# A change to a kernel

A Trainium2 kernel in raw Bass. Each change is traced through the code before it is run; then its result is given, and at the end why.

## The inputs

From the reference program:

~~~python
D_MODEL = 1024
BATCH = 1
SEQ = 256
DEPTH = 1
GRID_W = 64
N_MEM = 256
EPS = 1e-6
ATT_HEADS = 8
ATT_KV_HEADS = 2
ATT_HEAD_DIM = 64
ATT_WIDTH = ATT_HEADS * ATT_HEAD_DIM
KV_WIDTH = ATT_KV_HEADS * ATT_HEAD_DIM
ROPE_THETA = 10000.0
Q_BLOCK = 128
SGU_GROUPS = 4
SGU_WIDTH = 512
SGU_GROUP_CH = SGU_WIDTH // SGU_GROUPS
SGU_CHUNK = 128
IN_COLS = ATT_WIDTH + 2 * KV_WIDTH + 2 * SGU_WIDTH + 2 * D_MODEL
X_HEADS = 4
X_HEAD_DIM = 128
X_WIDTH = X_HEADS * X_HEAD_DIM
N_GROUPS = 4
EXPERTS_PER_GROUP = 4
N_EXPERTS = N_GROUPS * EXPERTS_PER_GROUP
TOP_K = 2
D_EXPERT = 512
DEPTH_2 = 2
N_MIXERS = 4
HEADS_PER_GROUP = 4
GROUP_WIDTH = D_MODEL // N_MIXERS
HD = GROUP_WIDTH // HEADS_PER_GROUP
MIX_WIDTH = N_MIXERS * GROUP_WIDTH
NSA_HEADS = HEADS_PER_GROUP
NSA_CMP_LEN = 32
NSA_CMP_STRIDE = 16
NSA_CMP_HIDDEN = 4 * HD
NSA_SEL_LEN = 64
NSA_TOPK = 16
NSA_WINDOW = 512
DIFF_HEADS = HEADS_PER_GROUP
DIFF_QK_DIM = HD // 2
DIFF_V_DIM = HD
GLA_HEADS = HEADS_PER_GROUP
HG_DK = HD
def setup_inputs(seed=0):
    out = dict(first_inputs(seed))
    for name, value in second_inputs(seed + 1).items():
        if name != "x":
            out[name + "_2"] = value
    return out
def setup_inputs(seed=0):
    import zlib
    import numpy as np
    out = dict(_drawn_inputs(seed))
    spreads = {}
    factors = {'nsa_qk_gain_2': 3.591,
     'diff_qk_gain_2': 3.562,
     'gla_norm_2': 2.947,
     'hgrn_norm_2': 3.634,
     'ple_norm_2': 19.249,
     'diff_lambda_2': 2.776,
     'diff_norm_2': 4.055}
    for name, (base, spread) in spreads.items():
        noise = np.random.default_rng([zlib.crc32(name.encode()), seed]).standard_normal(out[name].shape)
        drawn = base * np.exp(spread * noise) if base else spread * noise
        out[name] = __import__('jax').numpy.asarray(drawn.astype(out[name].dtype))
    for name, factor in factors.items():
        out[name] = (out[name] * factor).astype(out[name].dtype)
    return out
~~~

## The kernel

This version passes the check below. Parts that the changes do not touch are left out, as marked.

~~~python
from contextlib import ExitStack, contextmanager
import math
import numpy as np
import concourse.bass as bass
from concourse import mybir
F32 = mybir.dt.float32
F32R = mybir.dt.float32r
ALU = mybir.AluOpType
ACT = mybir.ActivationFunctionType
AXX = mybir.AxisListType.X
P = 128
SEQ = 256
HALVES = SEQ // P
D = 1024
KT = D // P
EPS = 1e-6
BANK = 512
# ... lines 18 to 22 left out
N_EXP1, N_EXP2 = 16, 8
D_FF = 3584
FF = 512
FF_STEPS = D_FF // FF
LAYERS = 2
MH = 4
DIFF_QK = 32
GLA_DK = 32
GLA_RANK = 16
GLA_TAU = 16.0
PLE = 256
CMP_LEN, CMP_STRIDE = 32, 16
# ... lines 35 to 40 stand in the diff
           ga=(1792, 1024), gb=(2816, 1024))
IN1_COLS = 3840
IN2_SIZES = dict(nq=256, kc=64, vc=64, ks=64, vs=64, kw=64, vw=64, ng=12, dq=256, dk=256, dv=256,
                 gq=128, gk=128, gv=256, glr=16, gog=256, rq=256, rf=256, ri=256, rog=256)
# ... lines 45 to 49 left out
def shape_constants():
    cols, parts = {}, []
    def put(name, a):
        a = np.asarray(a, np.float32).reshape(P, -1)
        cols[name] = (sum(x.shape[1] for x in parts), a.shape[1])
        parts.append(a)
# ... lines 56 to 73 left out
    put("gate_sums", np.stack(sums, 1))
    put("gate_cross", np.stack([t > i, t <= i], 1))
    j = t
    pairs_of = [((j // (2 * s)) == (i // (2 * s))) & ((j % (2 * s)) < s) & ((i % (2 * s)) >= s) for s in LEVELS]
    put("level_mask", np.stack([*pairs_of, i == j], 1))
# ... lines 79 to 84 stand in the diff
    def __init__(self, sem):
        self.sem, self.total, self.base = sem, 0, 0
    def inc(self, ins, by=1):
        ins.then_inc(self.sem, by)
        self.total += by
        return ins
    def at(self, k):
        return self.base + k
class Piece:
    def __init__(self, n, src, a, width):
        self.n, self.src, self.a, self.width = n, src, a, width
        self.early = False
class WeightStream:
    RAW, FINE, AHEAD = 12, 4, 2
    def __init__(self):
        self.items, self.count = [], 0
    def add(self, src, a, width):
        self.items.append(Piece(self.count, src, a, width))
        self.count += 1
def fused_layers(nc, A, consts_dram, const_cols, out):
    ctx = ExitStack()
    with ctx:
        build(nc, ctx, A, consts_dram, const_cols, out)
def build(nc, ctx, A, consts_dram, const_cols, out):
    def sb(name, shape, stack=ctx, dtype=F32):
        return stack.enter_context(nc.sbuf_tensor(name, shape, dtype))
    serial = [0]
    def tmp(stack, name, shape, dtype=F32):
        serial[0] += 1
        return sb(f"{name}_{serial[0]}", shape, stack, dtype)
    def tmp_split(stack, name, shape):
        return tmp(stack, name + "_hi", shape, F32R), tmp(stack, name + "_lo", shape, F32R)
    signals = {}
    def S(name):
        if name not in signals:
            signals[name] = Signal(ctx.enter_context(nc.semaphore(name)))
        return signals[name]
    @contextmanager
    def stage():
        for s in signals.values():
            s.base = s.total
        with nc.Block() as block:
            yield block
    v, sc, pe = nc.vector, nc.scalar, nc.tensor
    ring = sb("ring", [P, WeightStream.RAW, 1024])
    ring_hi = sb("ring_hi", [P, WeightStream.FINE, 1024], dtype=F32R)
    ring_lo = sb("ring_lo", [P, WeightStream.FINE, 1024], dtype=F32R)
    x = sb("x", [P, HALVES, D])
    xT = (sb("xT_hi", [P, KT, SEQ], dtype=F32R),
          sb("xT_lo", [P, KT, SEQ], dtype=F32R))
    consts = sb("consts", [P, consts_dram.shape[1]])
    def const(name):
        a, w = const_cols[name]
        return consts[:, a:a + w]
    ident = const("ident")
    eps = const("eps")
    psum = ctx.enter_context(nc.psum_tensor("psum", [P, 8 * BANK], F32))
    def bank(b, n=1):
        return psum[:, b * BANK:(b + n) * BANK]
# ... lines 144 to 158 left out
    g_mix, g_cross, g_mem, g_moe = (col_param("c_" + n, A[n][0]) for n in ("g_mix", "g_cross", "g_mem", "g_moe"))
# ... lines 160 to 172 left out
    def stream_matrix(w):
        k, n = w.shape
        for c in range(0, n, FF):
            width = min(FF, n - c)
# ... lines 177 to 183 left out
    class Experts:
# ... lines 185 to 194 left out
        def src(self, k, cur, prev):
# ... lines 196 to 205 left out
        def iterations(self, e, body):
            E, C = self.E, self.C
            def step(ex, c, last=False):
                return (ex, c, isinstance(c, int) and c == 0, last or (isinstance(c, int) and c == C - 1))
# ... lines 210 to 250 left out
    RAW, FINE = ws.RAW, ws.FINE
    params_loaded = S("params_loaded")
    arrived = [ctx.enter_context(nc.semaphore(f"piece_in_raw_slot{s}")) for s in range(RAW)]
    hi_ready, lo_ready, used = (ctx.enter_context(nc.semaphore(n)) for n in
# ... lines 255 to 257 left out
    def raw_view(buf, slots, num, a, width):
        w = buf[:, num[0] % slots, :].rearrange("p (a n) -> p a n", a=a)
        return w if width * a == 1024 else w[:, :, 0:width]
# ... lines 261 to 268 left out
    def make_hi(e, num, a=2, width=FF):
        e.wait_ge(arrived[num[0] % RAW], num[1] * 16 + 16 * (num[0] // RAW + 1))
        if not (isinstance(num[1], int) and num[0] + 12 * num[1] < FINE):
            e.wait_ge(used, count_after(num, 1 - FINE))
        sc.activation(raw_view(ring_hi, FINE, num, a, width), raw_view(ring, RAW, num, a, width), ACT.Copy) \
            .then_inc(hi_ready, 1)
    def make_lo(e, num, a=2, width=FF):
        e.wait_ge(hi_ready, count_after(num))
        v.tensor_tensor(raw_view(ring_lo, FINE, num, a, width), raw_view(ring, RAW, num, a, width),
                        raw_view(ring_hi, FINE, num, a, width).bitcast(F32), ALU.subtract).then_inc(lo_ready, 1)
    def make_his(e, pcs):
        for p in pcs:
            make_hi(e, (p.n, 0), p.a, p.width)
    def make_los(e, pcs):
        for p in pcs:
            make_lo(e, (p.n, 0), p.a, p.width)
# ... lines 285 to 307 left out
    def sync_stage(block, loads=()):
        @block.sync
        def _(sp):
            for dst, src in loads:
                params_loaded.inc(sp.dma_start(dst, src), 16)
            issue_loads(sp)
            if loads:
                sp.wait_ge(params_loaded.sem, params_loaded.total)
    def transposes(jobs, width, dst, scale=None):
# ... lines 317 to 323 left out
            def _(e):
                for g, group in enumerate(groups):
                    for m, n in enumerate(group):
                        last = pe.transpose(psum[0:width, g * BANK + m * P:g * BANK + (m + 1) * P], jobs[n], ident)
                    done.inc(last)
# ... lines 329 to 365 left out
        def _(e):
            for h in range(HALVES):
                sq.inc(sc.activation(junk[:, h, :], src[:, h, :], ACT.Square, accum_out=ss[:, h:h + 1]))
            e.wait_ge(sq.sem, sq.at(HALVES))
            rms_done.inc(sc.activation(rms, ss, ACT.Sqrt, scale=1.0 / D, bias=eps))
    def flat(pair):
        return tuple(t[:].rearrange("p k n -> p (k n)") for t in pair)
    def normed_T(src, gain, dst, xn=None):
# ... lines 374 to 383 left out
                def _(e):
                    e.wait_ge(rms_done.sem, rms_done.at(1))
                    dve.inc(v.reciprocal(rinv[:], rms[:]))
                    e.wait_ge(dve.sem, dve.total)
                    for h in range(HALVES):
                        dve.inc(v.tensor_scalar(xn[:, h, :], src[:, h, :], rinv[:, h:h + 1], None, ALU.mult))
# ... lines 390 to 456 left out
            def _(e):
                make_his(e, to_split)
            @block.vector
            def _(e):
                make_los(e, to_split)
                e.wait_ge(used, got[-1].n + 1)
                copied.inc(v.tensor_copy(dst[:], psum[:, 0:4 * BANK].rearrange("p (j n) -> p j n", j=4)[:, :, 0:SEQ]))
    def last_bc(ap, n):
        return ap.unsqueeze(len(ap.shape)).to_broadcast([*ap.shape, n])
    def row_bc(ap, groups):
        for _ in groups:
            ap = ap.unsqueeze(1)
        return ap.to_broadcast([P, *groups, ap.shape[-1]])
# ... lines 470 to 493 left out
                def _(e):
                    for i, (_, _, _, d) in enumerate(items):
                        e.wait_ge(sums.sem, sums.at(i + 1))
                        roots.inc(sc.activation(rt[i][:], ss[i][:], ACT.Sqrt, scale=1.0 / d, bias=eps))
    def attend(jobs, scale):
# ... lines 499 to 512 left out
        with ExitStack() as st:
# ... lines 514 to 516 left out
            E_, PT_, O_ = ([tmp(st, n, shape) for _ in range(2)] for n, shape in (
                ("E", [P, nh * tiles * P]), ("PT", [P, nh * tiles, P]), ("O", [P, nh * dv])))
# ... lines 519 to 626 left out
        silu, hidden, hid_hi, hid, y_out = (S(n + tag) for n in (
            "silu_ready", "hidden_made", "hidden_hi_ready", "hidden_ready", "expert_output_added"))
        counted = (silu, hidden, hid_hi, hid, y_out)
# ... lines 630 to 738 left out
        first = [to_take.pop(0) for _ in range(8)]
        group = to_take.pop(0)
        group.early = sum(p.early for p in first)
        for _ in range(4):
            last = to_take.pop(0)
        taken[0] = last.n + 1
        group.next = take_early()
# ... lines 746 to 752 left out
    def make_dispatch(to, ex):
        col = 1 + ex if isinstance(ex, int) else bass.ds(ex + 1, 1)
        col = slice(col, col + 1) if isinstance(ex, int) else col
        for h in range(HALVES):
            last = v.tensor_scalar(to[:, h, :], const("iota"), place[:, h, col], chosen[:, h, col],
                                   ALU.is_equal, ALU.mult)
        return last
    gathered_psum = psum[:, 5 * BANK:7 * BANK].rearrange("p (k s) -> p k s", k=KT)
    def sparse_experts(group, xn, tag):
# ... lines 762 to 765 left out
        (silu, rows_done, hT_t, hT_hi, hT_lo, next_p, gathered, xg_hi_ok, xg_ok,
         ret_p, ret_t, ret_ok, y_hi_ok, y_ok, scattered, added) = (
            ctx.enter_context(nc.semaphore(n + tag)) for n in names)
        E, C = group.E, group.C
        end = group.n0 + 12 * group.steps
        def gathers(cur):
            return cur and cur[3] and not (C > 1 and isinstance(cur[0], int) and cur[0] == E - 1)
        def used_before(i):
            return end if i is None else count_after(group.number(0, i), 0)
        def programs(st):
            s_g, rows = tmp(st, "silu_g", [P, FF]), tmp(st, "hidden_rows", [P, FF])
            h_hi, h_lo = tmp_split(st, "hT", [P, 4, P])
            xg_hi, xg_lo = tmp_split(st, "xg", [P, KT, P])
            disp, ret = tmp(st, "dispatch", [P, HALVES, P]), tmp(st, "return_p", [P, HALVES, P])
            retT = tmp(st, "return_pT", [P, HALVES, P], F32R)
            y_hi, y_lo = tmp_split(st, "y", [P, D])
            Y = bank(3, 2)
            def first_gather():
# ... lines 784 to 787 left out
                    def _(e):
                        e.wait_ge(d.sem, d.at(1))
                        g.inc(gather_rows(xn, disp))
                    @block.vector
                    def _(e):
                        d.inc(make_dispatch(disp, 0))
                        e.wait_ge(h.sem, h.at(1))
                        l.inc(v.tensor_tensor(xg_lo[:], gathered_psum, xg_hi[:].bitcast(F32), ALU.subtract))
                    @block.scalar
                    def _(e):
                        e.wait_ge(g.sem, g.at(1))
                        h.inc(sc.activation(xg_hi[:], gathered_psum, ACT.Copy))
            def tensor(e):
                def gate_or_up(part, qs, i):
# ... lines 802 to 810 left out
                def body(i, cur, prev, done):
                    if cur:
                        if cur[2] and not (isinstance(cur[0], int) and cur[0] == 0):
                            e.wait_ge(xg_ok, cur[0])
                        if prev:
                            e.wait_ge(silu, i)
# ... lines 817 to 822 left out
                    if done is not None:
# ... lines 824 to 826 left out
                        last.then_inc(ret_t, 1)
                    if cur:
                        gate_or_up(1, range(2), i)
                    if done is not None:
                        e.wait_ge(ret_ok, done + 2)
                        e.wait_ge(y_ok, done + 2)
                        for h in range(HALVES):
                            for c in range(2):
                                to = bank((5 if h == 0 else 3) + c)
# ... lines 836 to 838 left out
                            last.then_inc(scattered, 1)
                    if cur:
                        gate_or_up(1, range(2, 4), i)
                        if gathers(cur):
                            e.wait_ge(next_p, cur[0] + 1)
                            if C > 1:
                                e.wait_ge(added, cur[0] * 2 + 2)
                            elif done is not None:
                                e.wait_ge(added, done * 2 + 3)
                            gather_rows(xn, disp).then_inc(gathered, 1)
                    if prev:
                        e.wait_ge(hT_lo, i)
                        if done is not None:
                            e.wait_ge(added, done * 2 + 4)
                        for j in range(4):
                            num = group.number(8 + j, i, cur)
                            e.wait_ge(lo_ready, count_after(num))
# ... lines 856 to 860 left out
                            last.then_inc(used, 1)
                group.iterations(e, body)
            def scalar(e):
                def body(i, cur, prev, done):
# ... lines 865 to 867 left out
                    if done is not None:
                        e.wait_ge(used, used_before(i))
                        sc.activation(y_hi[:], Y, ACT.Copy).then_inc(y_hi_ok, 1)
                    if cur:
                        for k in range(4, 8):
                            make_hi(e, group.number(k, i))
                        e.wait_ge(used, count_after(group.number(3, i)))
                        if prev:
                            e.wait_ge(rows_done, i)
                        sc.activation(s_g[:], bank(0), ACT.Silu).then_inc(silu, 1)
                    if prev:
                        e.wait_ge(hT_t, i)
                        sc.activation(h_hi[:].rearrange("p j s -> p (j s)"), bank(2), ACT.Copy).then_inc(hT_hi, 1)
                    if done is not None:
                        e.wait_ge(ret_t, done + 2)
                        sc.activation(retT[:].rearrange("p h t -> p (h t)"), bank(7)[:, 0:SEQ], ACT.Copy).then_inc(ret_ok, 1)
# ... lines 884 to 886 left out
                    if gathers(cur):
                        e.wait_ge(used, count_after(group.number(7, i)))
                        e.wait_ge(gathered, cur[0] + 1)
                        sc.activation(xg_hi[:], gathered_psum, ACT.Copy).then_inc(xg_hi_ok, 1)
# ... lines 891 to 893 left out
            def vector(e):
                def body(i, cur, prev, done):
                    if done is not None:
                        make_dispatch(ret, done).then_inc(ret_p, 1)
# ... lines 898 to 900 left out
                    if done is not None:
                        e.wait_ge(y_hi_ok, done + 2)
                        v.tensor_tensor(y_lo[:], Y, y_hi[:].bitcast(F32), ALU.subtract).then_inc(y_ok, 1)
# ... lines 904 to 906 left out
                    if gathers(cur):
                        then_registers(e)
                        make_dispatch(disp, cur[0] + 1).then_inc(next_p, 1)
                    if prev:
                        e.wait_ge(hT_hi, i)
                        v.tensor_tensor(h_lo[:].rearrange("p j s -> p (j s)"), bank(2),
                                        h_hi[:].rearrange("p j s -> p (j s)").bitcast(F32), ALU.subtract).then_inc(hT_lo, 1)
                        for k in (8, 9):
                            make_lo(e, group.number(k, i, cur), 1, 1024)
                    if done is not None:
                        col = slice(done + 1, done + 2) if isinstance(done, int) else bass.ds(done + 1, 1)
                        for h in range(HALVES):
                            e.wait_ge(scattered, done * 2 + 3 + h)
                            then_registers(e)
                            b = 5 if h == 0 else 3
                            v.scalar_tensor_tensor(out=x[:, h, :], in0=bank(b, 2), scalar=comb[:, h, col],
                                                   in1=x[:, h, :], op0=ALU.mult, op1=ALU.add).then_inc(added, 1)
                            e.wait_ge(added, done * 2 + 3 + h)
# ... lines 925 to 927 left out
                    if cur:
                        e.wait_ge(used, count_after(group.number(7, i)))
                        e.wait_ge(silu, 1 if isinstance(i, int) and i == 0 else i + 1)
                        v.tensor_tensor(rows[:], s_g[:], bank(1), ALU.mult).then_inc(rows_done, 1)
                    if gathers(cur):
                        e.wait_ge(xg_hi_ok, cur[0] + 1)
                        v.tensor_tensor(xg_lo[:], gathered_psum, xg_hi[:].bitcast(F32), ALU.subtract).then_inc(xg_ok, 1)
                    if i is None:
                        make_los(e, group.next)
                    then_registers(e)
# ... lines 938 to 960 stand in the diff
                @block.tensor
                def _(e):
                    either(e, sparse[0], dense[0])
                @block.scalar
                def _(e):
                    either(e, sparse[1], dense[1])
                @block.vector
                def _(e):
                    either(e, sparse[2], dense[2])
    def all_tokens_experts(combine):
        group = take_group()
        with ExitStack() as st:
            programs, counted = dense_experts(group, combine, "")
# ... lines 974 to 981 left out
    def route(jobs, finish):
        done = S("router_ready")
        with stage() as block:
            sync_stage(block)
            @block.tensor
            def _(e):
                for w, c, n in jobs:
                    for h in range(HALVES):
                        for k in range(KT):
                            for m, part in enumerate(xT):
                                last = pe.matmul(bank(h)[:, c:c + n], part[:, k, h * P:(h + 1) * P].bitcast(F32),
                                                 w[:, k, :], start=(k == 0 and m == 0), stop=(k == KT - 1 and m == 1))
# ... lines 994 to 1002 stand in the diff
        def step(ins, sig=dve):
            sig.inc(ins)
            e.wait_ge(sig.sem, sig.total)
# ... lines 1006 to 1009 left out
        step(v.scalar_tensor_tensor(out=cand, in0=cand, scalar=-64.0, in1=row_bc(const("iota")[:, 0:n], [HALVES]),
                                    op0=ALU.mult, op1=ALU.add))
        step(v.tensor_reduce(idx, cand, AXX, ALU.min))
        step(v.tensor_tensor(onehot, cand, last_bc(idx, n), ALU.is_equal))
    def top_two_weights(e, step, scores, n, out_w, out_mask, t, other=None):
# ... lines 1015 to 1017 left out
        step(v.scalar_tensor_tensor(out=left, in0=one1, scalar=-3e38, in1=scores, op0=ALU.mult, op1=ALU.add))
# ... lines 1019 to 1031 left out
    def hybrid_mixers(layer, L2):
# ... lines 1033 to 1055 left out
        product(xT, KT, IN2_COLS, copy_to=u, loads=loads)
# ... lines 1057 to 1061 left out
        with ExitStack() as st:
# ... lines 1063 to 1079 left out
                def _(e):
                    gates.inc(sc.activation(gate[:], uc("ng").rearrange("p h (n b) -> p h n b", b=3), ACT.Sigmoid))
                @block.vector
                def _(e):
                    for h in range(HALVES):
                        kv = u[:, h, a0:a0 + 2 * HD].rearrange("p (j d) -> p j d", j=2)
                        dve.inc(v.tensor_copy(twice[:, h, :, :, :], kv.unsqueeze(2).to_broadcast([P, 2, 2, HD])))
# ... lines 1087 to 1091 left out
            hid, hid_e = (tmp(st, n, [N_CMP, 2, CMP_HID]) for n in ("cmp_hid", "cmp_sig"))
# ... lines 1093 to 1098 left out
            ready, ready_hi, sig, act_hid, hT, hTc, out2, ssr, root, kn, knT = (S(n) for n in (
                "blocks_ready", "blocks_hi_ready", "hidden_sigmoid", "hidden_active", "hidden_transposed", "hiddenT_copied",
                "compressed_ready", "group_sums", "group_roots", "key_normed", "key_transposed"))
            with stage() as block:
                sync_stage(block)
                @block.vector
                def _(e):
# ... lines 1106 to 1119 left out
                    e.wait_ge(hT.sem, hT.at(1))
# ... lines 1121 to 1204 left out
                def _(e):
                    e.wait_ge(dots_ready.sem, dots_ready.at(1))
                    exp_ready.inc(sc.activation(dots[:], dots[:], ACT.Exp))
# ... lines 1208 to 1221 left out
                def _(e):
                    for h in range(HALVES):
                        both = o8[:, h, :, :].rearrange("p (n c) d -> p n c d", c=2)
                        dve.inc(v.tensor_tensor(od[:, h, :, :], both[:, :, 0, :], both[:, :, 1, :], ALU.add))
                    dve.inc(v.tensor_scalar(d_norm[:], d_norm[:], 1.0 - lam_init, None, ALU.mult))
            group_norms([(od[:], heads_of(mix[:, :, 256:512], HD), d_norm[:], HD)])
        def linear_attention(q, k, log_g, vals, groups, dk, dst):
            nh = P // dk
            with ExitStack() as st:
# ... lines 1231 to 1237 left out
                for g in range(groups):
# ... lines 1239 to 1273 left out
                    ready, masked, sums, masked_a, o, taken_o = (S(n) for n in (
                        "pairs_ready", "pairs_masked", "pairs_summed", "cross_copied", "attended", "output_copied"))
                    jobs = [(h, n) for h in range(HALVES) for n in range(nh)]
                    with stage() as block:
                        sync_stage(block)
                        @block.tensor
                        def _(e):
                            def pv(m):
# ... lines 1282 to 1287 left out
                                to = bank(6 + m % 2)[:, 0:HD]
# ... lines 1289 to 1330 left out
                        def _(e):
                            for m, (h, n) in enumerate(jobs):
                                if h:
                                    e.wait_ge(ready.sem, ready.at(m + 1))
# ... lines 1335 to 1345 left out
                    def _(e):
                        sig.inc(sc.activation(sg[:], uc(gate_name), ACT.Silu))
                    @block.vector
                    def _(e):
                        e.wait_ge(sig.sem, sig.at(1))
                        dve.inc(v.tensor_tensor(dst, dst, sg[:], ALU.mult))
        with ExitStack() as st:
            gT = tmp(st, "glrT", [GLA_RANK, SEQ])
# ... lines 1354 to 1359 left out
                def _(e):
                    for h in range(HALVES):
                        last = pe.matmul(bank(h)[:, 0:P], gT[:, h * P:(h + 1) * P], w_gate2[:], start=True, stop=True)
                    pre.inc(last)
# ... lines 1364 to 1375 left out
                def _(e):
                    act = S("act_chain")
                    e.wait_ge(abs_ready.sem, abs_ready.at(1))
                    act.inc(sc.activation(ab[:], ab[:], ACT.Exp, scale=-1.0))
                    e.wait_ge(act.sem, act.total)
                    log_ready.inc(sc.activation(ab[:], ab[:], ACT.Ln, scale=1.0, bias=const("all_ones")[:, 0:1]))
# ... lines 1382 to 1384 left out
        with ExitStack() as st:
            f, k1 = (tmp(st, n, [P, HALVES, MH * HD]) for n in ("forget", "hkeys"))
            lb, top = (tmp(st, n, [P, MH * HD]) for n in ("lower_bound", "lb_max"))
            ex = tmp(st, "lb_exp", [P, LAYERS, MH * HD])
# ... lines 1389 to 1425 left out
        product(xT, KT, D, add_to=x)
    with stage() as block:
        @block.sync
        def _(sp):
            for dst, src in small[:3]:
                params_loaded.inc(sp.dma_start(dst, src), 16)
            sp.wait_ge(params_loaded.sem, params_loaded.total)
    comb, chosen, place = (sb(n, [P, HALVES, N_EXP1 + 2]) for n in ("comb", "chosen", "place"))
    largest = ctx.enter_context(nc.sbuf_tensor("largest_count", [P, 1], mybir.dt.int32))
    def clear_routing(gain_row, src):
        with stage() as block:
            @block.sync
            def _(sp):
                gain_loaded.inc(sp.dma_start(gain_row[:], src.partition_broadcast(P)), 16)
                issue_loads(sp)
            dve = S("dve_chain")
            @block.vector
            def _(e):
                for t in (comb, chosen, place):
# ... lines 1445 to 1451 stand in the diff
            with stage() as block:
                sync_stage(block)
                @block.tensor
                def _(e):
                    before, ones = const("before"), const("all_ones")
# ... lines 1457 to 1461 left out
                    counted.inc(pe.matmul(bank(2)[:, 0:n], ones, m[1], start=False, stop=True))
                @block.vector
                def _(e):
                    step = make_step(e)
                    e.wait_ge(counted.sem, counted.at(1))
# ... lines 1467 to 1472 stand in the diff
        product(xT, KT, IN1_COLS, copy_to=z, loads=small[3:])
        def zc(name, lo=0, width=None):
            a, w = IN1[name]
            return z[:, :, a + lo:a + (w if width is None else lo + width)]
        y_att = tmp(L1, "y_att", [P, HALVES, D])
# ... lines 1478 to 1518 left out
        with ExitStack() as st:
# ... lines 1520 to 1536 left out
                def _(e):
                    gelu.inc(sc.activation(vn[:], zc("sv"), ACT.Gelu_apprx_tanh))
                    gelu.inc(sc.activation(u[:], zc("su"), ACT.Gelu_apprx_tanh))
                    e.wait_ge(var_ready.sem, var_ready.at(1))
                    root.inc(sc.activation(rt[:], var[:], ACT.Sqrt, scale=1.0 / SGU_W, bias=eps))
# ... lines 1542 to 1575 left out
            uT = tmp_split(st, "uT", [P, 4, SEQ])
# ... lines 1577 to 1583 left out
            def _(e):
                for n in ("ga", "gb"):
                    gates.inc(sc.activation(zc(n), zc(n), ACT.Sigmoid))
# ... lines 1587 to 1596 left out
        product(xT, KT, D, add_to=x)
    with ExitStack() as st:
# ... lines 1599 to 1603 left out
        product_T(xT, cqT, loads=[(mem[:], A["mem"][0].rearrange("(h p) d -> p h d", p=P))])
# ... lines 1605 to 1608 left out
        attend([dict(heads=[(cqT[:, n, h * P:(h + 1) * P], ckT[:, n, :],
                             [cv[:, k, n * X_HD:(n + 1) * X_HD] for k in range(HALVES)]) for n in range(n0, n0 + 2)],
                     keys=SEQ, dv=X_HD, dst=catt[:, h, n0:n0 + 2, :])
                for h in range(HALVES) for n0 in (0, 2)], X_HD ** -0.5)
        cT = tmp_split(st, "cT", [P, 4, SEQ])
# ... lines 1614 to 1624 stand in the diff
        sel, c4, m4 = (tmp(st, n, [P, HALVES, PER_GROUP]) for n in ("sel", "c4", "m4"))
        gbest, gsum = tmp(st, "gbest", [P, HALVES]), tmp(st, "gsum", [P, HALVES])
        t = [tmp(st, n, [P, HALVES]) for n in ("best1", "best2", "idx")] + \
            [tmp(st, n, [P, HALVES, PER_GROUP]) for n in ("cand", "one1", "one2", "left")]
# ... lines 1629 to 1639 stand in the diff
                pick(step, gl[:], N_GROUPS, gbest[:], t[3], t[2], goh[:])
                step(v.tensor_tensor(ge[:], gl[:], last_bc(gbest[:], N_GROUPS), ALU.subtract), gshift)
                by_group = el[:].rearrange("p h (g e) -> p h g e", g=N_GROUPS)
                step(v.tensor_tensor(by_group, by_group, last_bc(goh[:], PER_GROUP), ALU.mult))
                step(v.tensor_reduce(sel[:], el[:].rearrange("p h (g e) -> p h e g", g=N_GROUPS), AXX, ALU.add))
# ... lines 1645 to 1647 left out
                top_two_weights(e, step, sel[:], PER_GROUP, c4[:], m4[:], t, other=gsum[:])
                for out_, in_ in ((comb, c4), (chosen, m4)):
                    step(v.tensor_tensor(out_[:, :, 1:1 + N_EXP1].rearrange("p h (g e) -> p h g e", g=N_GROUPS),
                                         in_[:].unsqueeze(2).to_broadcast([P, HALVES, N_GROUPS, PER_GROUP]),
# ... lines 1652 to 1663 stand in the diff
        junk = tmp(st, "junk", [P, HALVES, D])
        ss, rms, rinv = (tmp(st, n, [P, HALVES]) for n in ("ss", "rms", "rinv"))
        with stage() as block:
            @block.sync
            def _(sp):
                params_loaded.inc(sp.dma_start(g_final[:], A["g_final"].partition_broadcast(P)), 16)
                issue_loads(sp)
# ... lines 1671 to 1681 left out
    for layer in range(LAYERS):
        with ExitStack() as L2:
            hybrid_mixers(layer, L2)
        moe_x = ExitStack()
        xn = tmp(moe_x, "xn_moe", [P, HALVES, D])
        if layer % 2:
            gain_row = tmp(moe_x, "gain_row", [P, D])
# ... lines 1689 to 1708 left out
                    def _(e):
                        e.wait_ge(diff_ready.sem, diff_ready.at(1))
                        diff_exp.inc(sc.activation(t[1], t[1], ACT.Exp))
# ... lines 1712 to 1728 left out
                def _(e):
                    gates.inc(sc.activation(gate[:], gate[:], ACT.Sigmoid))
                @block.vector
                def _(e):
                    step = make_step(e)
                    e.wait_ge(gates.sem, gates.at(1))
                    step(v.tensor_tensor(gate[:], gate[:], proj[:], ALU.mult))
                    step(v.tensor_tensor(x[:], x[:], gate[:], ALU.add))
# ... lines 1737 to 1739 left out
        def _(sp):
            stored.inc(sp.dma_start(out[0].rearrange("(h p) d -> p h d", p=P), x[:]), 16)
            sp.wait_ge(stored.sem, stored.total)
# ... lines 1743 to 1781 left out
~~~

## The check

Each version is built for the chip and then run in the instruction-level simulator with its race detector on. The run must end, and the outputs must be finite and agree with the reference within bounds. A version can fail by a data race, a semaphore race, a deadlock, NaN or inf, wrong values, a read of memory that it has not written, or a refusal by the build. The simulator fills memory that was never written with NaN and refuses most reads of bytes that still belong to an earlier tile. The race detector takes semaphore waits and drains, with what follows from them, as order. Queue order serves between TensorE's matmuls and transposes, except in the row-tile case below; on another engine it does not order a compute instruction's write after an earlier compute instruction's read, whatever the distance. It also counts as data races, when nothing orders them, two engines on one PSUM bank and 32-partition quadrant, reads included; two matmuls from different row tiles of one tiling mode into one bank and quadrant; and two Pool instructions in which different Q7 cores both read or both write the same 16 partitions, the cores being counted from each operand's start partition. A wait on an engine's compute instruction covers its earlier compute instructions. Most reads of SBUF or PSUM bytes last written under another tensor's name are refused, padding included.

## Change 1, to the kernel above

~~~diff
--- before.py
+++ after.py
@@ -35,6 +35,7 @@
 N_CMP = (SEQ - CMP_LEN) // CMP_STRIDE + 1
 CMP_HID = 4 * HD
 NEG = -1e30
+SLOTS = 64
 LEVELS = [64, 32, 16, 8, 4, 2, 1]
 N_LEVELS = len(LEVELS)
 IN1 = dict(q=(0, 512), k=(512, 128), v=(640, 128), su=(768, 512), sv=(1280, 512),
@@ -79,6 +80,7 @@
     put("iota", np.tile(np.arange(P, dtype=np.float32), (P, 1)))
     put("before", t < i)
     put("all_ones", np.ones((P, P)))
+    put("fold", np.concatenate([np.eye(SLOTS), np.eye(SLOTS)]))
     put("eps", np.full((P, 1), EPS))
     return cols, np.ascontiguousarray(np.concatenate(parts, 1))
 class Signal:
@@ -938,23 +940,275 @@
                 group.iterations(e, body)
             return first_gather, tensor, scalar, vector
         return programs
+    def stacked_experts(group, xn_split, disp, ret, tag):
+        names = ("gate_copied", "up_copied", "rows_folded", "silu_ready", "hidden_ready", "hidden_hi_ready",
+                 "hidden_split", "output_copied", "return_transposed", "return_copied", "tokens_gathered",
+                 "tokens_copied", "outputs_scattered", "outputs_added")
+        (g_out, u_out, folded, silu, hid, hid_hi, hid_ok, y_out, ret_t, ret_ok, gathered, xg_ok, scattered, added) = (
+            ctx.enter_context(nc.semaphore(n + tag)) for n in names)
+        E = group.E
+        WIN = 4
+        QUARTERS = 4
+        COPIES = 5
+        fold = const("fold")
+        def gate_piece(i, q):
+            return group.n0 + q if i == 0 else group.n0 - 4 + 12 * i + q
+        def up_piece(i, q):
+            return gate_piece(i, q) + 4
+        def down_piece(ex, j):
+            return group.n0 + 16 + 12 * ex + j if ex < E - 1 else group.n0 - 4 + 12 * E + j
+        def gathers(i):
+            return i + 1 < E
+        def copied_before(i):
+            return KT + 2 * min(i, E - 1)
+        scatter_from = [0] * QUARTERS
+        scatter_plan = []
+        for i in range(E):
+            if i < 2:
+                scatter_plan.append(None)
+                continue
+            quarter = i % QUARTERS
+            scatter_plan.append((quarter, list(range(scatter_from[quarter], i - 1))))
+            scatter_from[quarter] = i - 1
+        rest = [list(range(scatter_from[quarter], E - 1)) for quarter in range(QUARTERS)]
+        rest_banks = (5, 7, 0, 1)
+        def programs(st):
+            xg = tmp(st, "xg", [P, KT, WIN, 2 * SLOTS], F32R)
+            g_sb, u_sb = tmp(st, "gate_rows", [P, FF]), tmp(st, "up_rows", [P, FF])
+            s_g, hidden = tmp(st, "silu_gT", [P, 4, SLOTS]), tmp(st, "hiddenT", [P, 4, SLOTS])
+            hT = tmp(st, "hT", [P, 4, 2 * SLOTS], F32R)
+            y = tmp(st, "y_rows", [P, WIN, D])
+            retT = tmp(st, "return_pT", [P, COPIES, SEQ])
+            gT, uT = (bank(2)[:, n * 4 * SLOTS:(n + 1) * 4 * SLOTS].rearrange("p (j s) -> p j s", j=4) for n in range(2))
+            def gather(k, first, to):
+                for part in range(2):
+                    for h in range(HALVES):
+                        last = pe.matmul(to[:, part * WIN * SLOTS:(part + 1) * WIN * SLOTS],
+                                         xn_split[part][:, h, k * P:(k + 1) * P],
+                                         disp[:, h, first:first + WIN, :],
+                                         start=(h == 0), stop=(h == HALVES - 1))
+                return last
+            def copy_gathered(copy, k, first, src):
+                for a in range(first, first + WIN):
+                    if a == first or a % WIN == 0:
+                        b = min(first + WIN, (a // WIN + 1) * WIN)
+                        last = copy(xg[:, k, a % WIN:a % WIN + b - a, :].rearrange("p e (c s) -> p c e s", c=2),
+                                    src.rearrange("p (c e s) -> p c e s", c=2, e=WIN)[:, :, a - first:b - first, :])
+                return last
+            def first_gather():
+                g, h, l = (S(n) for n in ("first_gathered", "first_copied_act", "first_copied_dve"))
+                with stage() as block:
+                    sync_stage(block)
+                    @block.tensor
+                    def _(e):
+                        for k in range(KT):
+                            g.inc(gather(k, 0, bank(k)))
+                    @block.vector
+                    def _(e):
+                        for k in range(0, KT, 2):
+                            e.wait_ge(g.sem, g.at(k + 1))
+                            l.inc(copy_gathered(v.tensor_copy, k, 0, bank(k)))
+                    @block.scalar
+                    def _(e):
+                        for k in range(1, KT, 2):
+                            e.wait_ge(g.sem, g.at(k + 1))
+                            h.inc(copy_gathered(sc.copy, k, 0, bank(k)))
+            def two_passes(to, lhsT, piece, a, width, col, start, stop):
+                w = [raw_view(r, FINE, (piece, 0), a, width)[:, col[0], col[1]] for r in (ring_hi, ring_lo)]
+                pe.matmul(to, lhsT, w[0], start=start, stop=False)
+                return pe.matmul(to, lhsT, w[1], start=False, stop=stop)
+            def tensor(e):
+                def gate_or_up(i, part, piece):
+                    for q in range(4):
+                        e.wait_ge(lo_ready, piece(i, q) + 1)
+                        for a in range(2):
+                            k = 2 * q + a
+                            last = two_passes(bank(part), xg[:, k, i % WIN, :], piece(i, q), 2, FF, (a, slice(0, FF)),
+                                              k == 0, k == KT - 1)
+                        last.then_inc(used, 1)
+                def scatter(to, quarter, experts, first, last):
+                    h, c = divmod(quarter, 2)
+                    for ex in experts:
+                        ins = pe.matmul(to, retT[:, ex % COPIES, h * P:(h + 1) * P], y[:, ex % WIN, c * BANK:(c + 1) * BANK],
+                                        start=(first and ex == experts[0]), stop=(last and ex == experts[-1]))
+                    return ins
+                def down(ex):
+                    e.wait_ge(hid_ok, ex + 1)
+                    if ex:
+                        e.wait_ge(y_out, ex)
+                    for j in range(4):
+                        e.wait_ge(lo_ready, down_piece(ex, j) + 1)
+                        for c in range(2):
+                            last = two_passes(bank(3 + c), hT[:, j, :], down_piece(ex, j), 1, 1024,
+                                              (0, slice(c * BANK, (c + 1) * BANK)), j == 0, j == 3)
+                        last.then_inc(used, 1)
+                def turn_return(ex):
+                    if gathers(ex):
+                        e.wait_ge(xg_ok, 2 * (ex + 1))
+                    for h in range(HALVES):
+                        last = pe.transpose(bank(6)[:, h * P:(h + 1) * P],
+                                            ret[:, h, ex, :], ident)
+                    last.then_inc(ret_t, 1)
+                def add_halves(ex):
+                    e.wait_ge(g_out, ex + 1)
+                    e.wait_ge(u_out, ex + 1)
+                    if ex:
+                        e.wait_ge(hid, ex)
+                    for src, to in ((g_sb, gT), (u_sb, uT)):
+                        for j in range(4):
+                            last = pe.matmul(to[:, j, :], src[:, j * P:(j + 1) * P], fold, start=True, stop=True)
+                    last.then_inc(folded, 1)
+                for i in range(E):
+                    if i:
+                        e.wait_ge(xg_ok, 2 * i)
+                        e.wait_ge(g_out, i)
+                    gate_or_up(i, 0, gate_piece)
+                    if i:
+                        turn_return(i - 1)
+                        add_halves(i - 1)
+                    gate_or_up(i, 1, up_piece)
+                    if gathers(i):
+                        if i:
+                            e.wait_ge(ret_ok, i)
+                        for n in range(2):
+                            first = min(i + 1, E - WIN)
+                            gather(2 * (i % 4) + n, first, bank(6 + n)).then_inc(gathered, 1)
+                    if scatter_plan[i]:
+                        quarter, experts = scatter_plan[i]
+                        e.wait_ge(y_out, experts[-1] + 1)
+                        e.wait_ge(ret_ok, experts[-1] + 1)
+                        if i > 2:
+                            e.wait_ge(added, i - 2)
+                        scatter(bank(5), quarter, experts, True, True).then_inc(scattered, 1)
+                    if i:
+                        down(i - 1)
+                turn_return(E - 1)
+                add_halves(E - 1)
+                e.wait_ge(y_out, E - 1)
+                e.wait_ge(ret_ok, E - 1)
+                e.wait_ge(added, E - 2)
+                for quarter in range(QUARTERS):
+                    if rest[quarter]:
+                        scatter(bank(rest_banks[quarter]), quarter, rest[quarter], True, False)
+                down(E - 1)
+                e.wait_ge(ret_ok, E)
+                e.wait_ge(y_out, E)
+                for quarter in range(QUARTERS):
+                    scatter(bank(rest_banks[quarter]), quarter, [E - 1], not rest[quarter], True).then_inc(scattered, 1)
+            def scalar(e):
+                def copy_output(ex):
+                    e.wait_ge(used, down_piece(ex, 3) + 1)
+                    sc.copy(y[:, ex % WIN, :], bank(3, 2)).then_inc(y_out, 1)
+                def copy_return(ex):
+                    e.wait_ge(ret_t, ex + 1)
+                    sc.copy(retT[:, ex % COPIES, :], bank(6)[:, 0:SEQ]).then_inc(ret_ok, 1)
+                def silu_of(ex):
+                    e.wait_ge(folded, ex + 1)
+                    sc.activation(s_g[:], gT, ACT.Silu).then_inc(silu, 1)
+                def high_hidden(ex):
+                    e.wait_ge(hid, ex + 1)
+                    sc.copy(hT[:, :, 0:SLOTS], hidden[:]).then_inc(hid_hi, 1)
+                for i in range(E):
+                    for q in range(group.early if i == 0 else 0, 4):
+                        make_hi(e, (gate_piece(i, q), 0))
+                    if i > 1:
+                        copy_output(i - 2)
+                    for q in range(4):
+                        make_hi(e, (up_piece(i, q), 0))
+                    e.wait_ge(used, gate_piece(i, 3) + 1)
+                    if i:
+                        e.wait_ge(folded, i)
+                    sc.copy(g_sb[:], bank(0)).then_inc(g_out, 1)
+                    if i:
+                        copy_return(i - 1)
+                        silu_of(i - 1)
+                        make_hi(e, (down_piece(i - 1, 0), 0), 1, 1024)
+                        high_hidden(i - 1)
+                        for j in range(1, 4):
+                            make_hi(e, (down_piece(i - 1, j), 0), 1, 1024)
+                    if gathers(i):
+                        for n in range(2):
+                            first = min(i + 1, E - WIN)
+                            e.wait_ge(gathered, 2 * i + n + 1)
+                            copy_gathered(sc.copy, 2 * (i % 4) + n, first, bank(6 + n)).then_inc(xg_ok, 1)
+                copy_output(E - 2)
+                copy_return(E - 1)
+                silu_of(E - 1)
+                make_hi(e, (down_piece(E - 1, 0), 0), 1, 1024)
+                high_hidden(E - 1)
+                for j in range(1, 4):
+                    make_hi(e, (down_piece(E - 1, j), 0), 1, 1024)
+                copy_output(E - 1)
+                make_his(e, group.next)
+            def vector(e):
+                def hidden_of(ex):
+                    e.wait_ge(silu, ex + 1)
+                    if ex:
+                        e.wait_ge(hid_hi, ex)
+                    v.tensor_tensor(hidden[:], s_g[:], uT, ALU.mult).then_inc(hid, 1)
+                def low_hidden(ex):
+                    e.wait_ge(hid_hi, ex + 1)
+                    v.tensor_tensor(hT[:, :, SLOTS:2 * SLOTS], hidden[:], hT[:, :, 0:SLOTS].bitcast(F32), ALU.subtract) \
+                        .then_inc(hid_ok, 1)
+                def add_to_x(n, quarter, b):
+                    h, c = divmod(quarter, 2)
+                    to = x[:, h, c * BANK:(c + 1) * BANK]
+                    e.wait_ge(scattered, n + 1)
+                    v.tensor_tensor(to, to, bank(b), ALU.add).then_inc(added, 1)
+                for i in range(E):
+                    for q in range(group.early if i == 0 else 0, 4):
+                        make_lo(e, (gate_piece(i, q), 0))
+                    if i > 2:
+                        add_to_x(i - 3, scatter_plan[i - 1][0], 5)
+                    for q in range(4):
+                        make_lo(e, (up_piece(i, q), 0))
+                    if i:
+                        hidden_of(i - 1)
+                        make_lo(e, (down_piece(i - 1, 0), 0), 1, 1024)
+                        low_hidden(i - 1)
+                        for j in range(1, 4):
+                            make_lo(e, (down_piece(i - 1, j), 0), 1, 1024)
+                    e.wait_ge(used, up_piece(i, 3) + 1)
+                    if i:
+                        e.wait_ge(folded, i)
+                    v.tensor_copy(u_sb[:], bank(1)).then_inc(u_out, 1)
+                add_to_x(E - 3, scatter_plan[E - 1][0], 5)
+                hidden_of(E - 1)
+                make_lo(e, (down_piece(E - 1, 0), 0), 1, 1024)
+                low_hidden(E - 1)
+                for j in range(1, 4):
+                    make_lo(e, (down_piece(E - 1, j), 0), 1, 1024)
+                for quarter in range(QUARTERS):
+                    e.wait_ge(added, E - 2)
+                    add_to_x(E - 2 + quarter, quarter, rest_banks[quarter])
+                e.wait_ge(added, E + 2)
+                make_los(e, group.next)
+            return first_gather, tensor, scalar, vector
+        return programs
     routed = [0]
-    def routed_experts(xn):
-        place_tokens(N_EXP2 if routed[0] else N_EXP1)
+    def expert_weight(h, ex):
+        return comb[:, h, slice(ex + 1, ex + 2) if isinstance(ex, int) else bass.ds(ex + 1, 1)]
+    def routed_experts(xn, stacked=None):
+        place_tokens(N_EXP2 if routed[0] else N_EXP1, stacked)
         routed[0] += 1
         group = take_group()
         tag = f"_of_moe{routed[0]}"
         with ExitStack() as st:
-            programs, counted = dense_experts(group, lambda h, ex: comb[:, h, slice(ex + 1, ex + 2) if isinstance(ex, int)
-                                                                        else bass.ds(ex + 1, 1)], "_dense" + tag)
-            dense = programs(st)
-            first_gather, *sparse = sparse_experts(group, xn, tag)(st)
+            programs, counted = dense_experts(group, expert_weight, "_dense" + tag)
+            if stacked:
+                with ExitStack() as fallback:
+                    dense = programs(fallback)
+                first_gather, *sparse = stacked_experts(group, xn, *stacked, tag)(st)
+            else:
+                dense = programs(st)
+                first_gather, *sparse = sparse_experts(group, xn, tag)(st)
+            limit = SLOTS if stacked else P
             first_gather()
             with stage() as block:
                 experts_sync(block, group)
                 def either(e, few, many):
                     count = e.value_load(largest[0:1, 0:1], min_val=0, max_val=SEQ)
-                    with e.If(count < P + 1):
+                    with e.If(count < limit + 1):
                         few(e)
                     with e.Else():
                         many(e)
@@ -994,9 +1248,9 @@
                 done.inc(last)
             finish(block, done)
     gain_loaded = S("gain_row_loaded")
-    def scale_tokens(e, step, xn, gain_row):
+    def scale_tokens(e, step, xn, gain_row, ready=None):
         e.wait_ge(gain_loaded.sem, gain_loaded.total)
-        step(v.tensor_tensor(xn[:], xn[:], row_bc(gain_row[:], [HALVES]), ALU.mult))
+        step(v.tensor_tensor(xn[:], xn[:], row_bc(gain_row[:], [HALVES]), ALU.mult), ready or S("dve_chain"))
     logits_psum = psum[:, 0:HALVES * BANK].rearrange("p (h c) -> p h c", h=HALVES)
     def make_step(e):
         dve = S("dve_chain")
@@ -1445,7 +1699,7 @@
                     last = v.memset(t[:], 0.0)
                 v.memset(bank(3, 2), 0.0)
                 dve.inc(last)
-    def place_tokens(n):
+    def place_tokens(n, stacked):
         counted, dve = S("tokens_counted"), S("dve_chain")
         with ExitStack() as st:
             top = tmp(st, "top_count", [P, 1])
@@ -1467,6 +1721,17 @@
                     step(v.tensor_copy(place[:, :, 1:n + 1], logits_psum[:, :, 0:n]))
                     step(v.tensor_reduce(top[:], bank(2)[:, 0:n], AXX, ALU.max))
                     step(v.tensor_copy(largest[:], top[:]))
+                    if stacked:
+                        disp, ret = stacked
+                        at, on = place[:, :, 1:n + 1], chosen[:, :, 1:n + 1]
+                        step(v.scalar_tensor_tensor(out=at, in0=at, scalar=1.0, in1=on, op0=ALU.add, op1=ALU.mult))
+                        step(v.tensor_scalar(at, at, -1.0, None, ALU.add))
+                        for h in range(HALVES):
+                            step(v.tensor_tensor(disp[:, h, :, :], const("iota")[:, 0:SLOTS].unsqueeze(1)
+                                                 .to_broadcast([P, n, SLOTS]), last_bc(at[:, h, :], SLOTS), ALU.is_equal))
+                            for c in range(2):
+                                dve.inc(v.tensor_tensor(ret[:, h, :, c * SLOTS:(c + 1) * SLOTS], disp[:, h, :, :].bitcast(F32),
+                                                        last_bc(comb[:, h, 1:n + 1], SLOTS), ALU.mult))
     with ExitStack() as L1:
         z = tmp(L1, "z", [P, HALVES, IN1_COLS])
         normed_T(x, g_mix, xT)
@@ -1614,11 +1879,14 @@
         transposes([catt[:, h, k, :] for k in range(4) for h in range(HALVES)], P, flat(cT))
         product(cT, 4, D, add_to=x)
     moe_x = ExitStack()
-    xn = tmp(moe_x, "xn_moe", [P, HALVES, D])
-    gain_row = tmp(moe_x, "gain_row", [P, D])
-    clear_routing(gain_row, A["g_moe_row"][0])
-    normed_T(x, g_moe, xT, xn)
+    xn_split = tmp_split(moe_x, "xn_moe", [P, HALVES, D])
+    disp1 = tmp(moe_x, "dispatch", [P, HALVES, N_EXP1, SLOTS], F32R)
+    ret1 = tmp(moe_x, "return_p", [P, HALVES, N_EXP1, 2 * SLOTS])
     with ExitStack() as st:
+        xn = tmp(st, "xn_rows", [P, HALVES, D])
+        gain_row = tmp(st, "gain_row", [P, D])
+        clear_routing(gain_row, A["g_moe_row"][0])
+        normed_T(x, g_moe, xT, xn)
         gl, goh = tmp(st, "gl", [P, HALVES, N_GROUPS]), tmp(st, "goh", [P, HALVES, N_GROUPS])
         ge = tmp(st, "ge", [P, HALVES, N_GROUPS])
         el = tmp(st, "el", [P, HALVES, N_EXP1])
@@ -1629,11 +1897,14 @@
         t = [a[:] for a in t]
         def finish(block, done):
             gshift, gexp = S("group_logits_max_ready"), S("group_exp_ready")
+            xn_scaled, xn_hi = S("tokens_scaled"), S("tokens_hi")
             diff_ready, diff_exp = S("top_two_difference"), S("top_two_exp")
             @block.vector
             def _(e):
                 step = make_step(e)
-                scale_tokens(e, step, xn, gain_row)
+                scale_tokens(e, step, xn, gain_row, xn_scaled)
+                e.wait_ge(xn_hi.sem, xn_hi.at(1))
+                step(v.tensor_tensor(xn_split[1][:], xn[:], xn_split[0][:].bitcast(F32), ALU.subtract))
                 e.wait_ge(done.sem, done.at(1))
                 step(v.tensor_tensor(gl[:], logits_psum[:, :, 0:N_GROUPS], row_bc(b_rg[:], [HALVES]), ALU.add))
                 step(v.tensor_tensor(el[:], logits_psum[:, :, 16:16 + N_EXP1], row_bc(b_re[:], [HALVES]), ALU.add))
@@ -1652,12 +1923,14 @@
                                          last_bc(goh[:], PER_GROUP), ALU.mult))
             @block.scalar
             def _(e):
+                e.wait_ge(xn_scaled.sem, xn_scaled.at(1))
+                xn_hi.inc(sc.copy(xn_split[0][:], xn[:]))
                 e.wait_ge(gshift.sem, gshift.at(1))
                 gexp.inc(sc.activation(ge[:], ge[:], ACT.Exp))
                 e.wait_ge(diff_ready.sem, diff_ready.at(1))
                 diff_exp.inc(sc.activation(t[1], t[1], ACT.Exp))
         route([(w_rg, 0, N_GROUPS), (w_re, 16, N_EXP1)], finish)
-    routed_experts(xn)
+    routed_experts(xn_split, (disp1, ret1))
     moe_x.close()
     with ExitStack() as st:
         g_final = tmp(st, "g_final", [P, D])
~~~

### Trace

1. The hunks, in order.
   - `SLOTS = 64`, and a constant "fold" of shape [128, 64].
   - `stacked_experts`: 14 semaphores, tiles `xg`, `g_sb`, `u_sb`, `s_g`, `hidden`, `hT`, `y`, `retT`, and all eight PSUM banks.
   - `routed_experts`: a `stacked` option, dense tiles allocated under a closed `fallback` stack, and limit 64.
   - `scale_tokens`: a `ready` signal.
   - `place_tokens`: fills `disp` and `ret`.
   - The first MoE: `xn_split`, `disp1`, `ret1` live in `moe_x`; `xn` and `gain_row` move into `st`; two new signals in `finish`.

2. Dispatch. `at` becomes (place+1)*chosen-1, so a token not chosen holds -1 and matches no iota value 0..63. Each dependent operation goes through `step`, which waits. The two `ret` writes per half use plain `dve.inc`, but they touch separate columns and have no reader in that stage. `disp` and `ret` are written in full for n=16, under their own names, before `first_gather`.

3. Token split. The vector scales `xn` and raises `xn_scaled`. The scalar waits `xn_scaled.at(1)` and writes `xn_split[0]`; the vector waits `xn_hi.at(1)` before subtracting into part 1. Both parts are written before `st` frees `xn`. This part is ordered.

4. Piece numbers. With E=16: i=0 uses n0+0..7; i=1 uses gate 8..11, up 12..15, down(0) 16..19; i=2 uses 20..27 and down(1) 28..31; i=15 uses 176..183, down(14) 184..187 and down(15) 188..191. That is 192 = 12*16 pieces. Scalar, vector and TensorE take them in one order. The left-out `src` fixes which matrix each number carries; nothing printed contradicts it.

5. Does the four-slot `xg` window hold the right expert? At i=0, k=0,1 receives experts 1..4; i=1 gives k=2,3 experts 2..5; i=2 gives k=4,5 experts 3..6; i=3 gives k=6,7 experts 4..7. Expert 4 finds every k covered. At i=11, k=6,7 gets 12..15, and i=12,13,14 give k=0,1, 2,3 and 4,5 the same experts, so expert 15 is complete. For first=1 the copy splits into slots 1..3 and slot 0. The overwrite of expert i's slot waits on `gathered`, whose matmul follows both projections, and step i+1 waits `xg_ok` at 2*(i+1). The window closes.

6. Gather flags. Part 0 occupies columns 0..255 and part 1 columns 256..511 of one bank. Part 1's start clears the bank's bits only after part 0 has finished both halves. The Trainium skill's PSUM page says such a start clears bits, not data, so part 0 stands. The folds in bank 2 and the transposes in bank 6 are single-matmul groups.

7. Bank 2. The scalar reads `gT`, then the vector reads `uT` after `silu`. The next fold waits `hid`. No two engines meet there. `g_sb` and `u_sb` are rewritten only after `folded` reaches i.

8. Is `hidden` rewritten while the vector's earlier read is unordered? `hidden_of(ex)` waits `silu` ex+1, which follows `folded` ex+1; that fold follows TensorE's `down(ex-1)`, which waited `hid_ok` ex, raised by the earlier vector read. The scalar read is covered by `hid_hi`. The same chain puts the `hT` rewrite after `down(ex-1)`.

9. Scatter plan. i=2 takes quarter 2 [0]; i=3 quarter 3 [0,1]; i=4 quarter 0 [0..2]; i=5 quarter 1 [0..3]; i=6 quarter 2 [1..4]. Later steps take experts i-5..i-2. The remainders are [11..14], [12..14], [13,14], [14], and expert 15 is added to each. Every expert reaches every quarter once.

10. `y` slot reuse. `copy_output(i-2)` overwrites expert i-6, last read by the scatter of step i-1. It waits for `used` from `down(i-2)`, issued after that scatter. At the end, expert 15 overwrites slot 3 (expert 11) only after `down(15)`, which follows the remainder scatter. `retT` has five slots; `copy_return(i-1)` overwrites expert i-6 after `ret_t` i, whose transpose follows the scatter of step i-1. Both rings hold.

11. Bank 6 in the tail. `turn_return(15)` has no `xg_ok` wait, and step 15 skips the `ret_ok` wait because nothing is gathered; its scatter waits only `ret_ok` 14. May it overwrite while `copy_return(14)` reads? Before it, `down(14)` waits `hid_ok` 15. That comes from `low_hidden(14)`, which waits `hid_hi` 15, raised by a scalar copy issued after `copy_return(14)`. The check says a wait on an engine's compute instruction covers its earlier compute instructions, so the read is ordered.

12. Other banks. Bank 5 is rewritten at step i after `added` i-2, covering all earlier adds. Remainder banks 7, 0 and 1 are free after `xg_ok` 30, `g_out` 16 and `u_out` 16. Banks 3 and 4 wait `y_out`. The vector's final count is 14+4 = 18 = E+2. Repeated quarters of `x` are ordered through TensorE's wait on `added`.

13. Deadlock. At step i the scalar's up pieces need `used` from the gate pieces, which TensorE finishes before it waits for the fold inputs of i-1. Those were copied in step i-1. `down(i-1)` needs `y_out` i-1, produced early in scalar step i. The vector's `add_to_x(i-3)` needs a scatter from step i-1, before `down(i-2)`. In the tail, `y_out` 15, `ret_ok` 15 and `added` 14 come from the first tail instructions. No cycle appears.

14. Arithmetic. Rows 0..63 hold the high part and 64..127 the low part; `fold` adds them before Silu, and the duplicated `ret` columns add the down rows. Matmul pairs are F32R with F32R or F32 with F32.

15. Space. Visible tiles: ring 48, fine rings 32, `x` 8, `xT` 16, MoE inputs 40, stacked tiles 45 KiB, 189 in all. Constants and parameters are partly left out, so the total cannot be formed. Dense tiles overlap the stacked ones, but either branch writes its own tiles before reading; `first_gather` writes only `xg`.

16. No printed line fails. The riskiest access is the last transpose into bank 6, closed by `hid_ok` through `hid_hi`. Residual doubt rests on hidden space and builder checks. The forecast is a pass.

Verdict before the run: it passes the check (chance of passing: 79 in 100).

### Result

The version passed the check. It also gave the right result on a Trainium2 chip.

## Why change 1 passed

A near version failed with a data race:

~~~text
RaceCondition: Single-core race (core 0)
READ(ring) without proper synchronization with prior op WRITE(ring) that updates piece_in_raw_slot0 to 128, but this READ only waited on piece_in_raw_slot0 >= 112. The prior op is SDMA packets on HWDGE queue of SP (qSPDynamicHW) engines 0,1,2,3,4,5,6,7,8,9,10,11,12,13,14,15 (#110 on engine 0).
[cut]
~~~

From that version to this one:

~~~diff
--- before.py
+++ after.py
@@ -957,5 +957,5 @@
             return gate_piece(i, q) + 4
         def down_piece(ex, j):
-            return group.n0 + 8 + 12 * ex + j if ex < E - 1 else group.n0 - 4 + 12 * E + j
+            return group.n0 + 16 + 12 * ex + j if ex < E - 1 else group.n0 - 4 + 12 * E + j
         def gathers(i):
             return i + 1 < E
~~~

It holds because every ring piece is taken exactly once, in stream order. In step i≥1 the engines take gate pieces from `group.n0 - 4 + 12 * i`, up pieces four later, and down pieces of expert i-1 from `group.n0 + 16 + 12 * ex + j`, which is `n0 + 4 + 12*i`. Step 1 is therefore 8..11, 12..15, 16..19 after n0, and step 2 starts at 20.

The near version's `group.n0 + 8 + 12 * ex + j` gives `n0 - 4 + 12*i` in step i: the gate numbers of that step again. The down projection then takes old gate pieces and skips its own four, while `used` still rises by four, so counts say pieces are finished that nobody read.

The message fits. `make_hi` waits for `16 * (num // RAW + 1)`: 112 on slot 0 means piece 72, and 128 means piece 84, the next tenant of that slot. A reread of 72 passes its old wait while the load of 84 writes the slot. The cut message does not name the reader, so the second-use `make_hi` or `make_lo` is likely; the refill condition is left out. The rule comes from the code: an arrival count covers one tenant of a slot.

The trace in hindsight. The forecast was right. Step 4 decided it: its numbering, 16..19 for down(0) and 192 pieces in all, is what the near version breaks, though the step never says that a reread would pass a stale `arrived` wait.

Step 13 is false in "`ret_ok` 15" coming "from the first tail instructions": count 15 is `copy_return(14)`, issued in loop step i=15. No deadlock follows. Step 15 is false as worded in "`first_gather` writes only `xg`": it also writes PSUM banks 0 to 7.

Step 4 leaves the matrix order to left-out `src`, and step 15 leaves the space total and guesses at the dense tiles. The passing build settles space, and the right values settle the piece order; a run of the dense branch is not shown.

To carry over. When a change hands a weight ring's pieces to a new consumer schedule, list the piece numbers of consecutive steps and check that each is taken once, in order, since a wait on a slot's older arrival count does not protect a reread from the refill.
